# A change to a kernel

A Trainium2 kernel in raw Bass. Each change is traced through the code before it is run; then its result is given, and at the end why.

## The inputs

From the reference program:

~~~python
D_MODEL = 1024
BATCH = 1
SEQ = 256
DEPTH = 2
CTX_LEN = 256
GRID_W = 64
N_DIR = 2
N_BRANCH = 3
BRANCH_WIDTH = 512
RMS_EPS = 1e-6
NEG_INF = -1e30
RWKV_HEAD = 64
RWKV_HEADS = BRANCH_WIDTH // RWKV_HEAD
RWKV_DECAY_LORA = 64
RWKV_A_LORA = 64
RWKV_V_LORA = 32
RWKV_G_LORA = 128
RWKV_LNX_EPS = 64e-5
NA_HEAD = 64
NA_HEADS = BRANCH_WIDTH // NA_HEAD
NA_WIN_R = 8
NA_WIN_C = 16
NA_QC = 16
NA_BAND = NA_QC + NA_WIN_C
NA_NCB = GRID_W // NA_QC
MLSTM_HEADS = 4
MLSTM_DQK = 64
MLSTM_DV = BRANCH_WIDTH // MLSTM_HEADS
MLSTM_CHUNK = 64
GATE_CAP = 15.0
ROPE_ROT = MLSTM_DQK // 4
ROPE_BASE = 10000.0
N_EXPERTS = 64
TOP_K = 8
N_GROUPS = 8
TOPK_GROUPS = 4
D_EXPERT = 128
D_SHARED = 256
ROUTED_SCALE = 2.5
RWKV_COLS = 3 * BRANCH_WIDTH + N_DIR * RWKV_DECAY_LORA + N_DIR * RWKV_A_LORA + RWKV_G_LORA
NA_COLS = 3 * BRANCH_WIDTH
MLSTM_QK = MLSTM_HEADS * MLSTM_DQK
MLSTM_COLS = 2 * MLSTM_QK + 2 * BRANCH_WIDTH + 2 * N_DIR * MLSTM_HEADS
GATE_COLS = N_BRANCH * D_MODEL
~~~

The reference program's inputs, by name, type and shape:

~~~text
x: float32 [1, 256, 1024]
c: float32 [1, 1024]
ctx: float32 [1, 256, 1024]
c_ctx: float32 [1024]
w_ada: float32 [2, 1024, 6144]
b_ada: float32 [2, 6144]
norm1_g: float32 [2, 1024]
norm2_g: float32 [2, 1024]
w_in: float32 [2, 1024, 8080]
rw_mu: float32 [2, 1920]
rw_w0: float32 [2, 2, 512]
rw_w2: float32 [2, 2, 64, 512]
rw_a0: float32 [2, 2, 512]
rw_a2: float32 [2, 2, 64, 512]
rw_k_k: float32 [2, 512]
rw_k_a: float32 [2, 512]
rw_r_k: float32 [2, 8, 64]
rw_g2: float32 [2, 128, 512]
rw_lnx_g: float32 [2, 512]
rw_lnx_b: float32 [2, 512]
rw_v0: float32 [1, 512]
rw_v1: float32 [1, 512, 32]
rw_v2: float32 [1, 32, 512]
na_qn_g: float32 [2, 64]
na_kn_g: float32 [2, 64]
na_rpb: float32 [2, 8, 15, 31]
ml_i_bias: float32 [2, 2, 4]
ml_f_bias: float32 [2, 2, 4]
ml_norm_g: float32 [2, 512]
w_branch: float32 [2, 3, 512, 1024]
w_out: float32 [2, 1024, 1024]
moe_router: float32 [2, 1024, 64]
moe_bias: float32 [2, 64]
moe_w_gate: float32 [2, 64, 1024, 128]
moe_w_up: float32 [2, 64, 1024, 128]
moe_w_down: float32 [2, 64, 128, 1024]
sh_w_gate: float32 [2, 1024, 256]
sh_w_up: float32 [2, 1024, 256]
sh_w_down: float32 [2, 256, 1024]
~~~

## The kernel

This version passes the check below. Parts that the changes do not touch are left out, as marked.

~~~python
from contextlib import ExitStack
import numpy as np
import concourse.bass as bass
from concourse import mybir
F32 = mybir.dt.float32
U32 = mybir.dt.uint32
ALU = mybir.AluOpType
ACT = mybir.ActivationFunctionType
AX = mybir.AxisListType
P = 128
D = 1024
KD = D // P
SEQ = 256
CTX = 256
T = CTX + SEQ
DEPTH = 2
# ... lines 17 to 26 left out
E_ROUTED = 64
E_ALL = E_ROUTED + 2
TOP_K = 8
# ... lines 30 to 32 left out
SLOTS = 128
HALF = SLOTS // 2
HEAVY = (32, 8)
ROWS_AHEAD = (6, 7)
RING = 8
# ... lines 38 to 49 left out
    at = 0
# ... lines 51 to 59 left out
    at = 0
# ... lines 61 to 72 left out
        at, n = CST[name]
# ... lines 74 to 76 left out
    half = np.arange(P) // HD
# ... lines 78 to 106 left out
    row = np.arange(P)[:, None]
# ... lines 108 to 118 left out
    def __init__(self, sem, base=0):
        self.sem = sem
        self.base = base
    def at(self, n):
        return self.base + n
# ... lines 124 to 126 left out
    def __init__(self, nc):
        self.nc, self.free, self.used, self.count = nc, [], [], 0
    def signals(self, *names, fresh=False):
        out = []
        for n in names:
            self.count += 1
            if fresh or not self.free:
                s = Signal(self.nc.alloc_semaphore(f"{n}_{self.count}"))
            else:
                s = self.free.pop(0)
            if not fresh:
                self.used.append(s)
            out.append(s)
        return out
# ... lines 141 to 143 left out
    def cst(self, name, rows=P):
        at, n = CST[name]
        return self.cst_sb[0:rows, at:at + n]
    def par(self, l, name, rows=P):
        at, n = PAR[name]
# ... lines 149 to 154 left out
    at, g = {2: (1, "n1"), 3: (1, "n1"), 8: (4, "n2"), 9: (4, "n2")}[b]
    for s in range(2):
        last = dve.scalar_tensor_tensor(
            out=k.mod[:, l, s, b * 4:(b + 1) * 4], in0=k.mod[:, l, s, b * 4:(b + 1) * 4], scalar=1.0,
            in1=k.par(l, g)[:, b * 4 - at * KD:(b + 1) * 4 - at * KD], op0=ALU.add, op1=ALU.mult)
# ... lines 160 to 162 left out
AHEAD = tuple(sum(p) for p in PLAN)
# ... lines 164 to 177 left out
        last = pe.matmul(out, k.gate_ring[:, v % k.slots, c], h[:, c], start=c == 0, stop=c == KD - 1)
# ... lines 179 to 191 left out
def stage_start(nc, k, x, h, pr):
# ... lines 193 to 198 left out
    with ExitStack() as ctx:
        tmp = ctx.enter_context(nc.sbuf_tensor("start_tmp", [P, KD, T], F32))
        rstd = ctx.enter_context(nc.sbuf_tensor("start_rstd", [P, T], F32))
        ring = ctx.enter_context(nc.sbuf_tensor("ada_ring", [P, 2, KD, 512], F32))
        cv = ctx.enter_context(nc.sbuf_tensor("cv", [P, KD, 2], F32))
        sg = ctx.enter_context(nc.sbuf_tensor("cv_sig", [P, KD, 2], F32))
        row = ctx.enter_context(nc.sbuf_tensor("mod_row", [P, 2, P], F32))
        psS = ctx.enter_context(nc.psum_tensor("start_ps", [P, 512], F32))
        ps = ctx.enter_context(nc.psum_tensor("mod_ps", [P, 2, 512], F32))
        psT = ctx.enter_context(nc.psum_tensor("modT_ps", [P, ADA_FIRST, 512], F32))
        blocks = [pr[:, 0:8].rearrange("p a t -> p (a t)").rearrange("p (k n) -> p k n", k=KD),
                  pr[:, 8:16].rearrange("p a t -> p (a t)").rearrange("p (k n) -> p k n", k=KD), ring[:, 0], ring[:, 1]]
        with nc.Block(no_gpsimd_drain=True) as block:
            @block.sync
            def _(sp):
                sp.dma_start(cv[:], k.d_c).then_inc(cst_in.sem, 16)
                sp.dma_start(k.cst_sb[:], k.d_cst).then_inc(cst_in.sem, 16)
                sp.dma_start(k.par_sb[:], k.d_par).then_inc(cst_in.sem, 16)
                for i in range(2):
                    sp.dma_start(x[:, 4 * i:4 * i + 4], k.d_xin[:, 4 * i:4 * i + 4]).then_inc(x_in[i].sem, 16)
                for j in range(ADA_FIRST):
                    sp.dma_start(blocks[j], k.d_ada[0, j].rearrange("p (k n) -> p k n", k=KD)).then_inc(ada_in[j].sem, 16)
                load_projection(sp, k, 0, 0)
                load_projection(sp, k, 0, 1)
            @block.scalar
            def _(act):
# ... lines 225 to 238 left out
                for c in range(KD):
                    act.activation(h[:, c, 0:CTX], tmp[:, c, 0:CTX], ACT.Identity, scale=k.mod[:, 0, 0, KD + c:KD + c + 1],
                                   bias=k.mod[:, 0, 0, c:c + 1])
# ... lines 242 to 252 left out
                    pe.transpose(psT[:, j, 0:P], row[:, j % 2], k.cst("ident")).then_inc(turned.sem, 1)
# ... lines 254 to 285 left out
        for s, n in zip((cst_in, x_in0, x_in1, silu, zeroed, block_done, row_out, turned, ready, sq_done, sum_done, root_done,
                         scaled),
                        (48, 16, 16, 2, 1, ADA_FIRST, ADA_FIRST, ADA_FIRST, 1, KD, 1, 1, KD)):
# ... lines 289 to 302 stand in the diff
                if s * CTX >= t0:
                    cols = slice(s * CTX, (s + 1) * CTX)
                    yield (h[:, c, cols], tmp[:, c, cols], k.mod[:, l, s, 4 * KD + c:4 * KD + c + 1],
                           k.mod[:, l, s, 3 * KD + c:3 * KD + c + 1])
# ... lines 307 to 313 stand in the diff
                    act.activation(tmp[:, c, t0:T], x[:, c, t0:T], ACT.Square).then_inc(sq_done.sem, 1)
                act.wait_ge(sum_done.sem, sum_done.at(1))
                act.activation(rstd[:, t0:T], ps[:, 0:N], ACT.Ln, scale=1.0 / D, bias=k.cst("eps")[:, 0:1]
                               ).then_inc(logged.sem, 1)
                act.wait_ge(logged.sem, logged.at(1))
                act.activation(rstd[:, t0:T], rstd[:, t0:T], ACT.Exp, scale=-0.5).then_inc(root_done.sem, 1)
# ... lines 320 to 348 stand in the diff
    ada = ADA_BLOCKS if l == 0 else []
# ... lines 350 to 356 left out
    win_in, ada_in, ring = k.win_in, (ada0, ada1, ada2), k.win_ring
    with ExitStack() as ctx:
        ps = ctx.enter_context(nc.psum_tensor(f"win_ps{l}", [P, NB, 512], F32))
        psA = ctx.enter_context(nc.psum_tensor(f"win_psA{l}", [P, 512], F32))
        psT = ctx.enter_context(nc.psum_tensor(f"win_psT{l}", [P, 512], F32))
        if NA:
            aring = ctx.enter_context(nc.sbuf_tensor("ada_ring2", [P, 3, KD, 512], F32))
            row = ctx.enter_context(nc.sbuf_tensor("mod_row2", [P, 2, P], F32))
# ... lines 365 to 403 left out
                    pe.transpose(psT[:, 0:P], row[:, a % 2], k.cst("ident")).then_inc(ada_turned.sem, 1)
# ... lines 405 to 516 left out
    win_in, ring = k.win_in, k.win_ring
    late = {R_T + c for c in range(KC)} | {GD_T} | {16 + t for t in (*range(NQ_T, NQ_T + 4), MQ_T, MQ_T + 1, *range(MO_T, MO_T + 4))}
    def first(n):
        return CTX if n in late else 0
# ... lines 521 to 529 left out
    first_of, pair_of, ends, bank = [], [], [], 0
# ... lines 531 to 541 left out
        def sb(name, shape):
            return ctx.enter_context(nc.sbuf_tensor(f"win_{name}{l}", shape, F32))
        ps = ctx.enter_context(nc.psum_tensor(f"win_ps{l}", [P, NB, 512], F32))
# ... lines 545 to 548 left out
        tmp = sb("tmp", [P, 2, 3, 256])
# ... lines 550 to 575 left out
            def _(sp):
                sp.dma_start(k.d_h, h[:]).then_inc(h_saved.sem, 16)
                for j in range(2, NBLK):
                    sp.wait_ge(done.sem, done.at(block_end[j - 2]))
                    load_projection(sp, k, l, j)
                sp.wait_ge(h_saved.sem, h_saved.at(16))
# ... lines 582 to 613 left out
            def _(act):
                for u, (pair, j, m) in enumerate(units):
                    q, n = first_of[u], 4 * j + m
                    act.wait_ge(done.sem, done.at(q + 1))
                    if pair:
                        if pair_of[u] >= 2:
                            act.wait_ge(taken.sem, taken.at(pair_of[u] - 1))
                        act.activation(p1[:, pair_of[u] % 2], ps[:, q % NB, 0:256], ACT.Copy).then_inc(act_out.sem, 1)
                    else:
                        act.activation((pr if n < 16 else pn)[:, n % 16, first(n):T], ps[:, q % NB, first(n):T], ACT.Copy
                                       ).then_inc(act_out.sem, 1)
# ... lines 625 to 696 left out
    FIRST = 2
# ... lines 698 to 701 left out
        def sb(name, shape):
            return ctx.enter_context(nc.sbuf_tensor(f"na_{name}{l}", shape, F32))
        bias = sb("bias", [P, HEADS, 2, SEQ])
# ... lines 705 to 717 left out
        psS = ctx.enter_context(nc.psum_tensor(f"na_psS{l}", [P, 4, 512], F32))
        psT = ctx.enter_context(nc.psum_tensor(f"na_psT{l}", [P, 2, 4, P], F32))
# ... lines 720 to 727 left out
            def _(sp):
                for v in range(min(NF, FIRST)):
                    load_gate(sp, k, l, v)
                sp.dma_start(bias[:], k.d_nab[l].rearrange("p (h q n) -> p h q n", h=HEADS, q=2)
                             ).then_inc(bias_in.sem, 16)
                for v in range(FIRST, NF):
                    load_gate(sp, k, l, v)
                if NF:
                    for i, (a, b) in enumerate(((0, NF - 1), (NF - 1, NF))):
                        sp.wait_ge(k.ahead_out.sem, k.ahead_out.at(b))
                        sp.dma_start(k.d_gates[:, k.first_unit + a:k.first_unit + b, c0:T], k.gates[:, a:b]
                                     ).then_inc(saved.sem, 16)
                        sp.wait_ge(saved.sem, saved.at(16 * i + 16))
# ... lines 741 to 924 left out
        def sb(name, shape):
            return ctx.enter_context(nc.sbuf_tensor(f"ml_{name}{l}", shape, F32))
# ... lines 927 to 953 left out
        psT = pp("psT", [P, 2, 512])
        tri = mc[:, 0:2 * P].rearrange("p (d n) -> p d n", d=2)
        sel = mc[0:8, 2 * P:].rearrange("p (r n) -> p r n", r=8)
# ... lines 957 to 973 left out
            def _(sp):
                for v in range(k.slots):
                    load_gate(sp, k, l, v)
                sp.dma_start(mc[:], k.d_mlc).then_inc(cst_in.sem, 16)
                for v in range(k.slots, NF):
                    load_gate(sp, k, l, v)
                sp.wait_ge(k.ahead_out.sem, k.ahead_out.at(HEAD + MID))
                sp.dma_start(k.d_gates[:, u0:u0 + HEAD + MID, c0:T], k.gates[:, 0:HEAD + MID]).then_inc(saved.sem, 16)
                sp.wait_ge(saved.sem, saved.at(16))
                sp.wait_ge(k.ahead_out.sem, k.ahead_out.at(NF))
                sp.dma_start(k.d_gates[:, u0 + HEAD + MID:u0 + NF, c0:T], k.gates[:, HEAD + MID:NF]).then_inc(saved.sem, 16)
                sp.wait_ge(saved.sem, saved.at(32))
            @block.gpsimd
            def _(pool):
                for d in range(2):
                    pool.memset(w[:, d], 0.0)
                pool.memset(vml[:, :, :, P:MV], 1.0).then_inc(zeroed.sem, 1)
# ... lines 991 to 1231 left out
    FIRST = VS
# ... lines 1233 to 1241 left out
        def sb(name, shape):
            return ctx.enter_context(nc.sbuf_tensor(f"rf_{name}{l}", shape, F32))
# ... lines 1244 to 1254 left out
        ps = ctx.enter_context(nc.psum_tensor(f"rf_ps{l}", [P, 4, 512], F32))
# ... lines 1256 to 1333 left out
            def _(pool):
                for c in range(KC):
                    pool.wait_ge(shifted.sem, shifted.at(KS + c + 1))
                    pool.tensor_scalar(ka[:, c], pr[:, K_T + c], k.par(l, "ka")[:, c:c + 1], None, ALU.mult)
                    pool.wait_ge(kk_raw.sem, kk_raw.at(c + 1))
                    pool.tensor_scalar(pr[:, K_T + c], pr[:, K_T + c], oka[:, c:c + 1], None, ALU.mult
                                       ).then_inc(ka_done.sem, 1)
# ... lines 1341 to 1459 left out
    sem = [dict(zip(names, k.signals(*[f"scan{d}_{n}" for n in names]))) for d in range(2)]
# ... lines 1461 to 1466 left out
        def sb(name, shape):
            return [ctx.enter_context(nc.sbuf_tensor(f"sc_{name}{l}{d}", shape, F32)) for d in range(2)]
# ... lines 1469 to 1479 left out
        M = [[room[:, b, d] for d in range(2)] for b in range(2)]
# ... lines 1481 to 1487 left out
        ps = [ctx.enter_context(nc.psum_tensor(f"sc_ps{l}{d}", [P, 4, 512], F32)) for d in range(2)]
# ... lines 1489 to 1498 left out
        psU = [half(d, 2, 0) for d in range(2)]
        psS = [half(d, 2, 1) for d in range(2)]
# ... lines 1501 to 1733 left out
                    last.then_inc(sem[d]["turned"].sem, 1)
# ... lines 1735 to 1794 left out
    (y_sum, mean_ps, cen, sq_done, var_ps, logged, root_done, bon_ps, bon_out, scaled, affine, out_done, h_in) = k.signals(
        "ro_ysum", "ro_mean", "ro_centred", "ro_sq", "ro_var", "ro_log", "ro_root", "ro_bonus", "ro_bonus_out", "ro_scaled",
        "ro_affine", "ro_out", "ro_h_in")
    t0 = 0 if l == 0 else CTX
    N = T - t0
    with ExitStack() as ctx:
        def sb(name, n):
            return ctx.enter_context(nc.sbuf_tensor(f"ro_{name}{l}", [P, n, N], F32))
# ... lines 1803 to 1810 left out
            def _(sp):
                sp.dma_start(h[:, :, t0:T], k.d_h[:, :, t0:T]).then_inc(h_in.sem, 16)
                for v in range(NF):
                    load_gate(sp, k, l, v)
# ... lines 1815 to 1881 left out
def stage_merge(nc, k, l, pr, pn, x, h, late_gates, t0, x_source):
    N = T - t0
    (bw0, bw1, gw0, gw1, wo_in, x_in, g_done, g_out, y_done, y_out, merged, o_done, x_done, ahead_in0, ahead_in1) = k.signals(
        "mg_b_in0", "mg_b_in1", "mg_g_in0", "mg_g_in1", "mg_wo_in", "mg_x_in", "mg_gate", "mg_gate_out", "mg_y",
        "mg_y_out", "mg_merged", "mg_o", "mg_x", "mg_ahead_in0", "mg_ahead_in1")
# ... lines 1887 to 1892 left out
    with ExitStack() as ctx:
        ring = ctx.enter_context(nc.sbuf_tensor(f"mg_ring{l}", [P, 2, NG + NB, P], F32))
# ... lines 1895 to 1899 left out
        psY = ctx.enter_context(nc.psum_tensor(f"mg_psY{l}", [P, 3, 512], F32))
# ... lines 1901 to 2005 left out
def expert_units(l):
# ... lines 2007 to 2009 left out
    for u in range(n):
        pair = (u + 1) * pairs // n > u * pairs // n
# ... lines 2012 to 2018 stand in the diff
    NH, NP, NU, UNITS = expert_units(l)
# ... lines 2020 to 2028 stand in the diff
                     *[f"xp_st{j}" for j in range(OUT)], fresh=True)
    w_in, g_in, stored = loop[0:RING], loop[RING:RING + AHEAD], loop[RING + AHEAD:]
    (table, rows_clear, waited, turned, xt_out, xg_done, xs_done, xa_done, flipped, flip_out, y_done, out0, out1, next_list,
     next_ps, next_out) = k.signals("xp_table", "xp_clear", "xp_waited", "xp_turned", "xp_xt", "xp_gu", "xp_sig", "xp_act", "xp_flip",
                          "xp_flip_out", "xp_y", "xp_out0", "xp_out1", "xp_next", "xp_next_ps", "xp_next_out", fresh=True)
# ... lines 2034 to 2041 stand in the diff
        y = sb("y", [P, OUT, D])
# ... lines 2043 to 2048 left out
        number = sb("number", [P, N])
# ... lines 2050 to 2054 left out
        oh = sb("oh", [P, NE])
        sc = sb("sc", [P, NTT, NE])
# ... lines 2057 to 2059 left out
        best = sb("best", [P, NTT, 8])
        rep = sb("rep", [P, NTT, GROUPS])
# ... lines 2062 to 2074 stand in the diff
        sw = ring[:, RING - 2:RING]
        spare = ring[:, RING - 4:RING - 2].rearrange("p s c n -> p (s c n)")[:, KD * T:]
        eq = spare[:, 0:NTT * 4 * NE].rearrange("p (t j e) -> p t j e", t=NTT, j=4)
        gt = spare[:, NTT * 4 * NE:NTT * 4 * NE + NE]
# ... lines 2079 to 2093 stand in the diff
        psLow, psHigh = bank[:, 1, 0:NU], bank[:, 0, 0:NH]
        psH = bank[:, 2:4].rearrange("p q (c n) -> p q c n", n=P)
        psKey, psOrder = bank[:, 2, 0:NE], bank[0:1, 2, NE:2 * NE + 4]
        psCount = bank[:, 3, 0:NTT * NE].rearrange("p (t e) -> p t e", e=NE)
        psNext = (psG[:, 0, 3 * P:3 * P + NU], psG[:, 1, 3 * P:3 * P + NH])
        psU = (psG, psY)
# ... lines 2100 to 2103 left out
        def rows_free(r, u):
            return r * NU + (AHEAD if u < AHEAD else u + 1)
        def out_free(r, u):
            return r * (NU // OUT * 16) + u // OUT * 16 + 16
# ... lines 2108 to 2113 stand in the diff
            def loops(eng):
# ... lines 2115 to 2123 stand in the diff
                    sp.wait_ge(ht_moved.sem, ht_moved.at(16 * (tt + 1)))
                sp.wait_ge(order_out.sem, order_out.at(1))
                R = loops(sp)
                sp.wait_ge(rows_clear.sem, 1)
# ... lines 2128 to 2142 left out
            def _(pool):
                pool.memset(k.scratch[:, 0:1], 0.0).then_inc(y_done.sem, NU)
                pool.memset(k.scratch[:, 1:2], 0.0).then_inc(turned.sem, AHEAD)
                pool.memset(k.scratch[:, 2:3], 0.0).then_inc(out0.sem, 1)
# ... lines 2147 to 2154 stand in the diff
                    pool.sem_inc(waited.sem, 1)
                    pool.indirect_dma_start(xg[:, u % AHEAD], None, k.d_ht[0:N],
                                            bass.IndirectOffsetOnAxis(ap=tok[:, column(u)], axis=0),
                                            bounds_check=N - 1, oob_is_err=False).then_inc(g_in[u % AHEAD].sem, 16)
# ... lines 2159 to 2178 left out
            def list_products(pe, low, high, done):
                pe.matmul(low[0:HALF], lists[0:NE], oh[0:NE, 0:NU], start=True, stop=True)
                pe.matmul(low[HALF:P, NH:NU], lists[0:NE], oh[0:NE, NU:NU + NP], start=True, stop=True)
# ... lines 2182 to 2194 stand in the diff
                        for c in range(4):
# ... lines 2196 to 2201 stand in the diff
                        last = pe.matmul(psM[s * NE:(s + 1) * NE, tt * P:(tt + 1) * P], pick[:, tt], k.cst("ident"),
                                         start=True, stop=True)
                last.then_inc(mask_ps.sem, 1)
# ... lines 2205 to 2237 stand in the diff
                pe.wait_ge(order_out.sem, order_out.at(1))
# ... lines 2239 to 2247 left out
                with pe.Fori(0, R) as r:
# ... lines 2249 to 2273 left out
                        pe.transpose(psG[:, u % 2, 2 * P:3 * P], a[:, u % 2], k.cst("ident")).then_inc(flipped.sem, 1)
# ... lines 2275 to 2287 left out
                    for u in range(NU):
# ... lines 2289 to 2298 left out
                        if u == NEXT_PE:
                            list_products(pe, *psNext, next_ps.sem)
                    flip(NU - 1)
                    down(NU - 1)
# ... lines 2303 to 2309 stand in the diff
                        if tt >= 2:
                            act.wait_ge(ht_moved.sem, ht_moved.at(16 * (tt - 1)))
                        act.activation(ht[:, tt % 2, q * 4:q * 4 + 4], psH[:, q], ACT.Copy).then_inc(ht_out.sem, 1)
# ... lines 2313 to 2343 left out
            def _(dve):
                def windowed(part):
                    if part == 0:
                        dve.scalar_tensor_tensor(out=window[:], in0=rank[:], scalar=lo[:], in1=number[:],
                                                 op0=ALU.is_gt, op1=ALU.mult)
                        dve.drain()
                    else:
                        dve.scalar_tensor_tensor(out=window[:], in0=rank[:], scalar=hi[:], in1=window[:],
                                                 op0=ALU.is_le, op1=ALU.mult)
                        dve.drain()
# ... lines 2354 to 2360 left out
                def targets(out, low, high):
# ... lines 2362 to 2377 stand in the diff
                dve.drain()
# ... lines 2379 to 2417 left out
                dve.tensor_scalar(key[:], rank[:, N - 1:N], float(NE), k.cst("ecol"), ALU.mult, ALU.subtract)
                dve.drain()
# ... lines 2420 to 2429 stand in the diff
                dve.tensor_reduce(pos[:], gt, AX.X, ALU.add)
                dve.drain()
                dve.tensor_scalar(oh[:], col[:], pos[:], None, ALU.is_equal).then_inc(ordered.sem, 1)
# ... lines 2433 to 2435 left out
                dve.tensor_scalar(lo[:], far[:], FAR, k.cst("upper")[:, 1:2], ALU.mult, ALU.add)
# ... lines 2437 to 2445 stand in the diff
                dve.tensor_scalar(cmax[:, 3:4], psOrder[:, NE:NE + 1], float(HEAVY[l]), None, ALU.is_gt)
# ... lines 2447 to 2450 left out
                dve.drain()
# ... lines 2452 to 2457 stand in the diff
                dve.wait_ge(list_ps.sem, list_ps.at(1))
                targets(dst, psLow, psHigh)
# ... lines 2460 to 2497 left out
                with dve.Fori(0, R) as r:
# ... lines 2499 to 2535 left out
                    for j in range(OUT):
# ... lines 2537 to 2543 stand in the diff
            s.advance(n)
def stage_combine(nc, k, l, x, t0, gj, h=None, pr=None):
    N = T - t0
    NTT = N // P
    SL, PER = 8, 2
    NG = TOP_K // PER
# ... lines 2550 to 2554 left out
    diag_done, summed, mixed, turned, x_done, out_done = k.signals(
        "cb_diag", "cb_summed", "cb_mixed", "cb_turned", "cb_x", "cb_out")
    sq_done, sum_done, root_done, scaled, h_done, x_saved = k.signals(
# ... lines 2558 to 2561 left out
    with ExitStack() as ctx:
# ... lines 2563 to 2565 left out
        if norm:
# ... lines 2567 to 2569 left out
            tmp = ctx.enter_context(nc.sbuf_tensor(f"cn_tmp{l}", [P, 2, KD, P], F32))
            rstd = ctx.enter_context(nc.sbuf_tensor(f"cn_rstd{l}", [P, 2, P], F32))
# ... lines 2572 to 2574 left out
        ps = ctx.enter_context(nc.psum_tensor(f"cb_ps{l}", [P, 2, KD, P], F32))
        d_y = k.d_y.rearrange("(t p g j) n -> t g p j n", p=P, g=NG, j=PER)
        with nc.Block(no_gpsimd_drain=True) as block:
# ... lines 2578 to 2597 left out
            if norm:
                @block.scalar
                def _(act):
# ... lines 2601 to 2603 left out
                    def root(tt):
# ... lines 2605 to 2607 left out
                        act.activation(rstd[:, tt % 2], psN[:, tt % 2, 0:P], ACT.Sqrt, scale=1.0 / D,
                                       bias=k.cst("eps")[:, 0:1]).then_inc(root_done.sem, 1)
                    def modulate(tt, end):
                        act.wait_ge(scaled.sem, scaled.at(tt + 1))
                        s = tt * P // CTX
                        for c in range(end):
                            last = act.activation(h[:, c, tt * P:(tt + 1) * P], tmp[:, tt % 2, c], ACT.Identity,
                                                  scale=k.mod[:, l + 1, s, KD + c:KD + c + 1],
# ... lines 2616 to 2657 left out
                        dve.tensor_scalar(diag[:, tt * NP + i], k.cst("ident"), gj[:, n:n + 1], None, ALU.mult
                                          ).then_inc(diag_done.sem, 1)
# ... lines 2660 to 2724 left out
def hybrid_backbone_kernel(nc, d):
# ... lines 2726 to 2728 left out
    k.d_rt, k.d_moe, k.d_out = d["rt"], d["moe"], d["out"]
# ... lines 2730 to 2733 left out
    k.d_ht = nc.dram_tensor("h_rows", (T, D), F32).ap()
    k.d_y = nc.dram_tensor("y_rows", (T * TOP_K, D), F32).ap()
    with ExitStack() as top:
        def keep(name, shape, dt=F32):
# ... lines 2738 to 2740 left out
        k.mod = keep("mod", [P, DEPTH, 2, 6 * KD])
        k.scratch = keep("scratch", [P, 8])
        k.silu = keep("cv_silu", [P, KD, 2])
# ... lines 2744 to 2750 stand in the diff
        for l in range(DEPTH):
            t0 = 0 if l < DEPTH - 1 else CTX
            with ExitStack() as lay:
                pr = lay.enter_context(nc.sbuf_tensor(f"pr{l}", [P, 16, T], F32))
                h = lay.enter_context(nc.sbuf_tensor(f"h1_{l}", [P, KD, T], F32))
                with ExitStack() as mix:
                    vna = mix.enter_context(nc.sbuf_tensor(f"vna{l}", [P, 4, C], F32))
                    vml = mix.enter_context(nc.sbuf_tensor(f"vml{l}", [P, 4, ML_HEADS, MV], F32))
                    with nc.sbuf_tensor(f"win_ring{l}", [P, 2, KD, 512], F32) as win_ring:
# ... lines 2760 to 2772 left out
                with ExitStack() as rw:
# ... lines 2774 to 2784 left out
                    stage_rwkv_readout(nc, k, l, pr, kk, g, sg, h, late_gates)
# ... lines 2786 to 2798 stand in the diff
def layout(i):
# ... lines 2800 to 2803 left out
    def wt(w, cols=None):
# ... lines 2805 to 2843 left out
    row, col = t // GRID_W, t % GRID_W
# ... lines 2845 to 2851 left out
    rt = np.concatenate([a["moe_router"].reshape(DEPTH, KD, P, E_ROUTED).transpose(0, 2, 1, 3).reshape(DEPTH, P, -1),
# ... lines 2853 to 2876 left out
~~~

## The check

Each version is built for the chip and then run in the instruction-level simulator with its race detector on. The run must end, and the outputs must be finite and agree with the reference within bounds. A version can fail by a data race, a semaphore race, a deadlock, NaN or inf, wrong values, a read of memory that it has not written, or a refusal by the build. The simulator fills memory that was never written with NaN and refuses most reads of bytes that still belong to an earlier tile.

## Change 1, to the kernel above

~~~diff
--- before.py
+++ after.py
@@ -289,14 +289,38 @@
             s.advance(n)
         for s in ada_in:
             s.advance(16)
-def stage_norm(nc, k, l, x, h, t0, wr):
-    sq_done, pair_done, sum_done, logged, root_done, scaled, h_done = k.signals(
-        "norm_sq", "norm_pair", "norm_sum", "norm_log", "norm_root", "norm_scaled", "norm_h")
+class Routing:
+    def __init__(self, nc, ctx, l):
+        def sb(name, shape):
+            return ctx.enter_context(nc.sbuf_tensor(f"rt_{name}{l}", shape, F32))
+        self.wr = sb("wr", [P, KD + 1, E_ROUTED])
+        self.xt = sb("xt", [P, 2, KD, SLOTS])
+        self.tri = sb("tri", [E_ROUTED, 2, E_ROUTED])
+        self.col = sb("col", [P, E_ROUTED])
+        self.eid = sb("eid", [E_ROUTED, 1])
+        self.psT = ctx.enter_context(nc.psum_tensor(f"xp_psT{l}", [P, 2, KD, SLOTS], F32))
+        spread = self.xt[:].rearrange("p s c n -> p (s c n)")
+        self.bank = self.psT[:].rearrange("p s (q c) n -> p (s q) (c n)", q=2)
+        N = T - (0 if l < DEPTH - 1 else CTX)
+        self.one, self.mT, self.base = (spread[:, j * T:j * T + N] for j in range(3))
+        self.segments = [j for j in range(2) if j * CTX >= T - N]
+        self.halves = [slice(j * E_ROUTED, (j + 1) * E_ROUTED) for j in range(len(self.segments))]
+        self.rest = spread[:, 3 * T:]
+def stage_norm(nc, k, l, x, h, t0, rt, xg, sw):
+    sq_done, pair_done, sum_done, logged, root_done, scaled = k.signals(
+        "norm_sq", "norm_pair", "norm_sum", "norm_log", "norm_root", "norm_scaled")
+    clear, cleared, weighted, biased, scored, score_scaled = k.signals(
+        "rt_clear", "rt_cleared", "rt_weighted", "rt_biased", "rt_scores_ps", "rt_scaled")
     N = T - t0
+    segments, halves = rt.segments, rt.halves
+    M = len(segments) * E_ROUTED
+    psScore, psBias = rt.bank[:, 1, 0:N], rt.bank[:, 0, 0:1]
     BY_DVE = 2
     with ExitStack() as ctx:
         tmp = ctx.enter_context(nc.sbuf_tensor(f"norm_tmp{l}", [P, KD, T], F32))
         rstd = ctx.enter_context(nc.sbuf_tensor(f"norm_rstd{l}", [P, T], F32))
+        wrs = ctx.enter_context(nc.sbuf_tensor(f"rt_wrs{l}", [P, KD, M], F32))
+        bias = ctx.enter_context(nc.sbuf_tensor(f"rt_bias{l}", [P, 1], F32))
         ps = ctx.enter_context(nc.psum_tensor(f"norm_ps{l}", [P, 512], F32))
         def parts(c):
             for s in range(2):
@@ -307,7 +331,12 @@
         with nc.Block(no_gpsimd_drain=True) as block:
             @block.sync
             def _(sp):
-                sp.dma_start(wr[:], k.d_rt[l].rearrange("p (c n) -> p c n", n=E_ROUTED)).then_inc(k.wr_in.sem, 16)
+                sp.dma_start(rt.wr[:], k.d_rt[l].rearrange("p (c n) -> p c n", n=E_ROUTED)).then_inc(k.wr_in.sem, 16)
+                sp.dma_start(sw, k.d_moe[l, E_ROUTED:E_ALL].rearrange("a p (c n) -> p a c n", n=P)
+                             ).then_inc(k.sw_in.sem, 16)
+                sp.wait_ge(clear.sem, clear.at(1))
+                sp.dma_start(xg[:, 1:], xg[:, 0:1].broadcast_to([P, ROWS_AHEAD[l] - 1, D])).then_inc(cleared.sem, 16)
+                sp.wait_ge(cleared.sem, cleared.at(16))
             @block.scalar
             def _(act):
                 for c in range(KD):
@@ -320,29 +349,71 @@
                 for c in range(KD - BY_DVE):
                     act.wait_ge(scaled.sem, scaled.at(c + 1))
                     for out, src, scale, shift in parts(c):
-                        last = act.activation(out, src, ACT.Identity, scale=scale, bias=shift)
-                    last.then_inc(h_done.sem, 1)
+                        act.activation(out, src, ACT.Identity, scale=scale, bias=shift)
+                act.wait_ge(score_scaled.sem, score_scaled.at(len(segments)))
+                for j, half in enumerate(halves):
+                    score = rt.mT[half, j * CTX:(j + 1) * CTX]
+                    act.activation(score, score, ACT.Sigmoid, bias=bias[half])
+            @block.gpsimd
+            def _(pool):
+                pool.memset(xg[:, 0], 0.0).then_inc(clear.sem, 1)
+                pool.wait_ge(k.wr_in.sem, k.wr_in.at(16))
+                for half, seg in zip(halves, segments):
+                    pool.tensor_tensor(wrs[:, :, half], rt.wr[:, 0:KD],
+                                       k.mod[:, l, seg, 4 * KD:5 * KD].unsqueeze(2).broadcast_to([P, KD, E_ROUTED]),
+                                       ALU.mult).then_inc(weighted.sem, 1)
             @block.vector
             def _(dve):
                 for c in range(0, KD, 2):
                     dve.wait_ge(sq_done.sem, sq_done.at(c + 2))
-                    dve.tensor_tensor(tmp[:, c, t0:T], tmp[:, c, t0:T], tmp[:, c + 1, t0:T], ALU.add
-                                      ).then_inc(pair_done.sem, 1)
+                    dve.tensor_tensor(tmp[:, c, t0:T], tmp[:, c, t0:T], tmp[:, c + 1, t0:T], ALU.add)
+                    if c % 4 == 2:
+                        dve.drain()
+                        dve.tensor_tensor(tmp[:, c - 2, t0:T], tmp[:, c - 2, t0:T], tmp[:, c, t0:T], ALU.add
+                                          ).then_inc(pair_done.sem, 1)
+                NE, EMPTY = E_ROUTED, float(N * TOP_K)
+                dve.memset(rt.one, 1.0)
+                dve.tensor_scalar(rt.eid[:], k.cst("ecol", NE), float(NE - 1), None, ALU.add)
+                dve.drain()
+                dve.tensor_tensor_scan(rt.base, rt.one, rt.one, 0.0, ALU.mult, ALU.add)
+                dve.drain()
+                dve.tensor_scalar(rt.col[:], rt.base[:, 0:NE], -1.0, None, ALU.add)
+                dve.drain()
+                for s in range(2):
+                    dve.tensor_scalar(rt.tri[:, s], rt.col[0:NE], rt.eid[:], None, ALU.is_gt)
+                dve.tensor_scalar(rt.base, rt.base, -float(TOP_K), EMPTY + TOP_K, ALU.mult, ALU.add)
+                dve.wait_ge(biased.sem, biased.at(1))
+                dve.tensor_copy(bias[0:M], psBias[0:M])
                 dve.wait_ge(root_done.sem, root_done.at(1))
                 for c in range(KD):
                     dve.tensor_tensor(tmp[:, c, t0:T], x[:, c, t0:T], rstd[:, t0:T], ALU.mult).then_inc(scaled.sem, 1)
                 dve.drain()
                 for c in range(KD - BY_DVE, KD):
                     for out, src, scale, shift in parts(c):
-                        last = dve.tensor_scalar(out, src, scale, shift, ALU.mult, ALU.add)
-                    last.then_inc(h_done.sem, 1)
+                        dve.tensor_scalar(out, src, scale, shift, ALU.mult, ALU.add)
+                dve.wait_ge(scored.sem, scored.at(1))
+                for j, half in enumerate(halves):
+                    cols = slice(j * CTX, (j + 1) * CTX)
+                    dve.tensor_tensor(rt.mT[half, cols], psScore[half, cols], rstd[half, t0 + j * CTX:t0 + (j + 1) * CTX],
+                                      ALU.mult).then_inc(score_scaled.sem, 1)
             @block.tensor
             def _(pe):
-                for c in range(0, KD, 2):
-                    pe.wait_ge(pair_done.sem, pair_done.at(c // 2 + 1))
-                    last = pe.matmul(ps[:, 0:N], k.cst("ones"), tmp[:, c, t0:T], start=c == 0, stop=c == KD - 2)
+                pe.wait_ge(k.wr_in.sem, k.wr_in.at(16))
+                for half, seg in zip(halves, segments):
+                    for c in range(KD):
+                        last = pe.matmul(psBias[half], rt.wr[:, c], k.mod[:, l, seg, 3 * KD + c:3 * KD + c + 1],
+                                         start=c == 0, stop=c == KD - 1)
+                last.then_inc(biased.sem, 1)
+                for c in range(0, KD, 4):
+                    pe.wait_ge(pair_done.sem, pair_done.at(c // 4 + 1))
+                    last = pe.matmul(ps[:, 0:N], k.cst("ones"), tmp[:, c, t0:T], start=c == 0, stop=c == KD - 4)
                 last.then_inc(sum_done.sem, 1)
-        for s, n in zip((sq_done, pair_done, sum_done, logged, root_done, scaled, h_done), (KD, KD // 2, 1, 1, 1, KD, KD)):
+                pe.wait_ge(weighted.sem, weighted.at(len(segments)))
+                for c in range(KD):
+                    last = pe.matmul(psScore[0:M], wrs[:, c], x[:, c, t0:T], start=c == 0, stop=c == KD - 1)
+                last.then_inc(scored.sem, 1)
+        for s, n in zip((sq_done, pair_done, sum_done, logged, root_done, scaled, clear, cleared, weighted, biased, scored,
+                         score_scaled), (KD, 2, 1, 1, 1, KD, 1, 16, len(segments), 1, 1, len(segments))):
             s.advance(n)
 def stage_projection(nc, k, l, h, pr, pn, vna, vml):
     NBLK, NB = 10, 6
@@ -2012,7 +2083,7 @@
         units.append((pair, sum(x[0] == pair for x in units), e))
         e += 1 + pair
     return heavy, pairs, n, units
-def stage_moe(nc, k, l, x, t0, gj, ring, h, wr):
+def stage_moe(nc, k, l, x, t0, gj, ring, h, rt, xg):
     N = T - t0
     NTT = N // P
     NE, GS = E_ROUTED, E_ROUTED // GROUPS
@@ -2020,9 +2091,9 @@
     AHEAD = ROWS_AHEAD[l]
     EMPTY = float(N * TOP_K)
     user = [u for u, (pair, n, e) in enumerate(UNITS) for s in range(1 + pair)]
-    (sw_in, scored, score_out, picked, mask_ps, mask_out, rank_ps, keyed, key_ps, ordered, order_ps, order_out,
+    (scored, score_out, picked, mask_ps, mask_out, rank_ps, keyed, key_ps, ordered, order_ps, order_out,
      ht_ps, ht_out, ht_moved, gu_done, sig_done, act_done, d_done, x_done, listed, list_ps, count_ps, gj_done) = k.signals(
-        "sh_w_in", "rt_scores_ps", "rt_scores", "rt_picked", "rt_mask_ps", "rt_mask", "rt_nth_ps", "rt_keys",
+        "rt_scores_ps", "rt_scores", "rt_picked", "rt_mask_ps", "rt_mask", "rt_nth_ps", "rt_keys",
         "rt_keys_ps", "rt_ordered", "rt_order_ps", "rt_order", "ht_ps", "ht_out", "ht_moved", "sh_gu", "sh_sig", "sh_act",
         "sh_down", "sh_x", "rt_listed", "rt_list_ps", "rt_count_ps", "rt_gj")
     loop = k.signals(*[f"xp_w{j}" for j in range(RING)], *[f"xp_g{j}" for j in range(AHEAD)],
@@ -2034,8 +2105,7 @@
     with ExitStack() as ctx:
         def sb(name, shape, dt=F32):
             return ctx.enter_context(nc.sbuf_tensor(f"rt_{name}{l}", shape, dt))
-        xg = sb("xg", [P, AHEAD, D])
-        xt = sb("xt", [P, 2, KD, SLOTS])
+        xt, tri, col, eid, wr = rt.xt, rt.tri, rt.col, rt.eid, rt.wr
         sg = sb("sg", [P, 2, P])
         a = sb("a", [P, 2, P])
         aT = sb("aT", [P, 2, SLOTS])
@@ -2062,13 +2132,10 @@
         msk = sb("msk", [P, NTT, GROUPS])
         neg = sb("neg", [P, NTT, GROUPS])
         tot = sb("tot", [P, NTT])
-        tri = sb("tri", [NE, 2, NE])
-        col = sb("col", [P, NE])
         dg = sb("dg", [NE, NE])
         key = sb("key", [P, 1])
         pos = sb("pos", [P, 1])
         far = sb("far", [P, 1])
-        eid = sb("eid", [NE, 1])
         over = sb("over", [NE, 4])
         cmax = sb("cmax", [1, 8])
         unused = sb("unused", [1, OUT, 16])
@@ -2079,15 +2146,13 @@
         ht = y[:, 0:2].rearrange("p s (c n) -> p s c n", n=P)
         sgs = y[:, 2].rearrange("p (j n) -> p j n", j=2)
         acts = y[:, 3].rearrange("p (j n) -> p j n", j=2)
-        spread = xt[:].rearrange("p s c n -> p (s c n)")
-        one, mT, base = (spread[:, j * T:j * T + N] for j in range(3))
-        sel = spread[:, 3 * T:3 * T + NTT * NE].rearrange("p (t e) -> p t e", e=NE)
-        cut = spread[:, 3 * T + NTT * NE:3 * T + 2 * NTT * NE].rearrange("p (t e) -> p t e", e=NE)
+        one, mT, base = rt.one, rt.mT, rt.base
+        sel = rt.rest[:, 0:NTT * NE].rearrange("p (t e) -> p t e", e=NE)
+        cut = rt.rest[:, NTT * NE:2 * NTT * NE].rearrange("p (t e) -> p t e", e=NE)
         top = a[:].rearrange("p s n -> p (s n)")[:, 0:NTT * GROUPS * 8].rearrange("p (t q j) -> p t q j", q=GROUPS, j=8)
-        psT = ctx.enter_context(nc.psum_tensor(f"xp_psT{l}", [P, 2, KD, SLOTS], F32))
+        psT, bank = rt.psT, rt.bank
         psG = ctx.enter_context(nc.psum_tensor(f"xp_psG{l}", [P, 2, 512], F32))
         psY = ctx.enter_context(nc.psum_tensor(f"xp_psY{l}", [P, 2, 512], F32))
-        bank = psT[:].rearrange("p s (q c) n -> p (s q) (c n)", q=2)
         psS = bank[:, 0, 0:NTT * NE].rearrange("p (t e) -> p t e", e=NE)
         psNth = bank[:, 0, 0:N]
         psM = bank[:, 1, 0:N]
@@ -2108,6 +2173,7 @@
         def column(u):
             pair, n, e = UNITS[u]
             return slice(NH + n, NH + n + 1) if pair else slice(n, n + 1)
+        FIRST, LISTS = (5, 3) if l == 0 else (6, 14)
         NEXT_AT = 2
         NEXT_PE = 16
         with nc.Block(no_gpsimd_drain=True) as block:
@@ -2115,9 +2181,7 @@
                 return eng.value_load(passes[0:1, 0:1], min_val=1, max_val=T // SLOTS)
             @block.sync
             def _(sp):
-                sp.dma_start(sw, k.d_moe[l, E_ROUTED:E_ALL].rearrange("a p (c n) -> p a c n", n=P)
-                             ).then_inc(sw_in.sem, 16)
-                for tt in range(NTT):
+                for tt in range(2):
                     sp.wait_ge(ht_out.sem, ht_out.at(2 * (tt + 1)))
                     sp.dma_start(k.d_ht[tt * P:(tt + 1) * P], ht[:, tt % 2].rearrange("p c n -> p (c n)")
                                  ).then_inc(ht_moved.sem, 16)
@@ -2147,8 +2211,11 @@
                 pool.memset(k.scratch[:, 3:4], 0.0).then_inc(out1.sem, 1)
                 for j in range(OUT):
                     pool.dma_start(unused[:, j], k.d_par[0:1, 0:16]).then_inc(stored[j].sem, 16)
-                pool.memset(xg[:], 0.0).then_inc(rows_clear.sem, 1)
-                pool.wait_ge(rows_clear.sem, 1)
+                pool.memset(k.scratch[:, 5:6], 0.0).then_inc(rows_clear.sem, 1)
+                for tt in range(2, NTT):
+                    pool.wait_ge(ht_out.sem, ht_out.at(2 * (tt + 1)))
+                    pool.dma_start(k.d_ht[tt * P:(tt + 1) * P], ht[:, tt % 2].rearrange("p c n -> p (c n)")
+                                   ).then_inc(ht_moved.sem, 16)
                 pool.wait_ge(ht_moved.sem, ht_moved.at(16 * NTT))
                 def gather(r, u):
                     pool.wait_ge(turned.sem, rows_free(r, u))
@@ -2182,13 +2249,11 @@
                 pe.matmul(high[HALF:P], lists[NE:P], oh[NE:P, 0:NH], start=True, stop=True).then_inc(done, 1)
             @block.tensor
             def _(pe):
-                pe.wait_ge(k.wr_in.sem, k.wr_in.at(16))
                 for tt in range(NTT):
-                    for c in range(KD):
-                        last = pe.matmul(psS[:, tt], h[:, c, t0 + tt * P:t0 + (tt + 1) * P], wr[:, c],
-                                         start=c == 0, stop=c == KD - 1)
+                    half = rt.halves[tt * P // CTX]
+                    last = pe.transpose(psS[:, tt], rt.mT[half, tt * P:(tt + 1) * P], k.cst("ident")[half, half])
                 last.then_inc(scored.sem, 1)
-                for tt in range(NTT):
+                def turn_h(tt):
                     for q in range(2):
                         if tt:
                             pe.wait_ge(ht_out.sem, ht_out.at(2 * tt - 1 + q))
@@ -2196,6 +2261,13 @@
                             last = pe.transpose(psH[:, q, c], h[:, q * 4 + c, t0 + tt * P:t0 + (tt + 1) * P],
                                                 k.cst("ident"))
                         last.then_inc(ht_ps.sem, 1)
+                def shared_in(j, q, c):
+                    return pe.matmul(psU[j][:, q, 0:N], sw[:, j, q * KD + c], h[:, c, t0:T], start=c == 0, stop=c == KD - 1)
+                turn_h(0)
+                turn_h(1)
+                pe.wait_ge(k.sw_in.sem, k.sw_in.at(16))
+                for c in range(FIRST):
+                    shared_in(0, 0, c)
                 pe.wait_ge(picked.sem, picked.at(1))
                 for tt in range(NTT):
                     for s in range(2):
@@ -2205,33 +2277,36 @@
                 pe.wait_ge(mask_out.sem, mask_out.at(1))
                 pe.matmul(psNth, tri[:].rearrange("p s e -> p (s e)"), mT[0:NE], start=True, stop=True
                           ).then_inc(rank_ps.sem, 1)
+                pe.wait_ge(ht_out.sem, ht_out.at(4))
+                pe.wait_ge(keyed.sem, keyed.at(1))
+                pe.matmul(psKey, k.cst("ones", NE), dg[:], start=True, stop=True).then_inc(key_ps.sem, 1)
+                shared_in(0, 0, FIRST)
+                pe.wait_ge(ordered.sem, ordered.at(1))
+                pe.matmul(psOrder[:, 0:NE], eid[:], oh[0:NE], start=True, stop=True)
+                pe.matmul(psOrder[:, NE:NE + 4], k.cst("ones", NE)[:, 0:1], over[:], start=True, stop=True
+                          ).then_inc(order_ps.sem, 1)
+                for c in range(FIRST + 1, KD):
+                    shared_in(0, 0, c)
+                pe.wait_ge(order_out.sem, order_out.at(1))
+                for tt in range(2, NTT):
+                    turn_h(tt)
+                    for c in range(4 * (tt - 2), 4 * (tt - 1)):
+                        last = shared_in(0, 1, c)
+                for c in range(4 * (NTT - 2), KD):
+                    last = shared_in(0, 1, c)
+                last.then_inc(gu_done.sem, 1)
                 pe.wait_ge(ht_out.sem, ht_out.at(2 * NTT))
                 for tt in range(NTT):
                     last = pe.matmul(psCount[:, tt], mT[0:NE, tt * P:(tt + 1) * P], tri[:, 0], start=True, stop=True)
                 last.then_inc(count_ps.sem, 1)
-                pe.wait_ge(sw_in.sem, sw_in.at(16))
-                def shared_in(j, q, c):
-                    return pe.matmul(psU[j][:, q, 0:N], sw[:, j, q * KD + c], h[:, c, t0:T], start=c == 0, stop=c == KD - 1)
-                for c in range(4):
-                    shared_in(0, 0, c)
-                pe.wait_ge(keyed.sem, keyed.at(1))
-                pe.matmul(psKey, k.cst("ones", NE), dg[:], start=True, stop=True).then_inc(key_ps.sem, 1)
-                for c in range(4, KD if l else 6):
-                    shared_in(0, 0, c)
-                pe.wait_ge(ordered.sem, ordered.at(1))
-                pe.matmul(psOrder[:, 0:NE], eid[:], oh[0:NE], start=True, stop=True)
-                pe.matmul(psOrder[:, NE:NE + 4], k.cst("ones", NE)[:, 0:1], over[:], start=True, stop=True
-                          ).then_inc(order_ps.sem, 1)
-                for c in range(KD if l else 6, KD):
-                    shared_in(0, 0, c)
-                for c in range(KD):
-                    last = shared_in(0, 1, c)
-                last.then_inc(gu_done.sem, 1)
                 for c in range(KD):
                     shared_in(1, 0, c)
+                    if c == LISTS:
+                        pe.wait_ge(listed.sem, listed.at(1))
+                        list_products(pe, psLow, psHigh, list_ps.sem)
                 for c in range(KD):
                     last = shared_in(1, 1, c)
-                    if c == (0 if l == 0 else KD - 2):
+                    if c == LISTS - KD:
                         pe.wait_ge(listed.sem, listed.at(1))
                         list_products(pe, psLow, psHigh, list_ps.sem)
                 last.then_inc(gu_done.sem, 1)
@@ -2303,7 +2378,7 @@
             @block.scalar
             def _(act):
                 act.wait_ge(scored.sem, scored.at(1))
-                act.activation(sc[:], psS, ACT.Sigmoid).then_inc(score_out.sem, 1)
+                act.activation(sc[:], psS, ACT.Copy).then_inc(score_out.sem, 1)
                 for tt in range(NTT):
                     for q in range(2):
                         act.wait_ge(ht_ps.sem, ht_ps.at(2 * tt + q + 1))
@@ -2362,16 +2437,6 @@
                     dve.tensor_scalar(out[0:HALF], low[0:HALF], -1.0, EMPTY, ALU.mult, ALU.add)
                     dve.tensor_scalar(out[HALF:P, NH:NU], low[HALF:P, NH:NU], -1.0, EMPTY, ALU.mult, ALU.add)
                     return dve.tensor_scalar(out[HALF:P, 0:NH], high[HALF:P], -1.0, EMPTY, ALU.mult, ALU.add)
-                dve.memset(one, 1.0)
-                dve.tensor_scalar(eid[:], k.cst("ecol", NE), float(NE - 1), None, ALU.add)
-                dve.drain()
-                dve.tensor_tensor_scan(base, one, one, 0.0, ALU.mult, ALU.add)
-                dve.drain()
-                dve.tensor_scalar(col[:], base[:, 0:NE], -1.0, None, ALU.add)
-                dve.drain()
-                for s in range(2):
-                    dve.tensor_scalar(tri[:, s], col[0:NE], eid[:], None, ALU.is_gt)
-                dve.tensor_scalar(base, base, -float(TOP_K), EMPTY + TOP_K, ALU.mult, ALU.add)
                 dve.wait_ge(score_out.sem, score_out.at(1))
                 for tt in range(NTT):
                     dve.tensor_tensor(sel[:, tt], sc[:, tt], wr[:, KD], ALU.add)
@@ -2420,10 +2485,6 @@
                 dve.tensor_scalar(dg[:], k.cst("ident", NE)[:, 0:NE], key[0:NE], None, ALU.mult).then_inc(keyed.sem, 1)
                 for j, most in enumerate((HALF, SLOTS, 2 * SLOTS, 3 * SLOTS)):
                     dve.tensor_scalar(over[:, j:j + 1], rank[0:NE, N - 1:N], float(most), None, ALU.is_gt)
-                dve.wait_ge(rank_ps.sem, rank_ps.at(1))
-                dve.tensor_tensor(number[:], base, psNth, ALU.subtract)
-                dve.drain()
-                dve.tensor_tensor(number[:], number[:], mT, ALU.mult)
                 dve.wait_ge(key_ps.sem, key_ps.at(1))
                 dve.tensor_scalar(gt, psKey, key[:], None, ALU.is_gt)
                 dve.drain()
@@ -2437,9 +2498,6 @@
                 dve.tensor_scalar(inc[:], inc[:], float(HALF), None, ALU.add)
                 dve.drain()
                 dve.tensor_scalar(hi[:], lo[:], float(HALF), None, ALU.add)
-                dve.drain()
-                windowed(0)
-                windowed(1)
                 dve.wait_ge(order_ps.sem, order_ps.at(1))
                 dve.tensor_copy(perm[:], psOrder[:, 0:NE])
                 dve.tensor_scalar(cmax[:, 0:3], psOrder[:, NE + 1:NE + 4], 0.0, None, ALU.is_gt)
@@ -2452,6 +2510,13 @@
                 dve.tensor_scalar(cmax[:, 6:7], cmax[:, 5:6], 1.0, None, ALU.add)
                 dve.drain()
                 dve.tensor_copy(passes[:], cmax[:, 6:7]).then_inc(order_out.sem, 1)
+                dve.wait_ge(rank_ps.sem, rank_ps.at(1))
+                dve.tensor_tensor(number[:], base, psNth, ALU.subtract)
+                dve.drain()
+                dve.tensor_tensor(number[:], number[:], mT, ALU.mult)
+                dve.drain()
+                windowed(0)
+                windowed(1)
                 for j in range(HALF // 8):
                     last = eight(j)
                 last.then_inc(listed.sem, 1)
@@ -2537,7 +2602,7 @@
                         dve.wait_ge(stored[j].sem, (r + 1) * (NU // OUT * 16) + 16)
                     dve.tensor_copy(dst[:], nxt[:])
                     dve.tensor_scalar(tok[:], nxt[:], 3, None, ALU.logical_shift_right).then_inc(table.sem, 1)
-        for s, n in zip((k.wr_in, sw_in, scored, score_out, picked, mask_ps, mask_out, rank_ps, keyed, key_ps, ordered,
+        for s, n in zip((k.wr_in, k.sw_in, scored, score_out, picked, mask_ps, mask_out, rank_ps, keyed, key_ps, ordered,
                          order_ps, order_out, ht_ps, ht_out, ht_moved, gu_done, sig_done, act_done, d_done, x_done, listed,
                          list_ps, count_ps, gj_done),
                         (16, 16) + (1,) * 11 + (2 * NTT, 2 * NTT, 16 * NTT, 2, 2, 2, KD, KD, 1, 1, 1, 1)):
@@ -2744,7 +2809,7 @@
         k.win_in = k.signals("win_in0", "win_in1", fresh=True)
         k.ahead_in = k.signals(*[f"ahead_in{j}" for j in range(4)], fresh=True)
         k.ahead_done, k.ahead_out = k.signals("ahead_done", "ahead_out", fresh=True)
-        (k.wr_in,) = k.signals("rt_w_in", fresh=True)
+        k.wr_in, k.sw_in = k.signals("rt_w_in", "sh_w_in", fresh=True)
         pn = keep("pn", [P, 16, T])
         x = pn[:, NK_T:NK_T + KD]
         gj = [keep(f"gj{l}", [P, (T if l < DEPTH - 1 else CTX) // P * TOP_K]) for l in range(DEPTH)]
@@ -2786,13 +2851,15 @@
                     k.end_stage()
                 stage_merge(nc, k, l, pr, pn, x, h, late_gates, t0, k.d_x if l else k.d_xin)
                 k.end_stage()
-            with nc.sbuf_tensor(f"rt_wr{l}", [P, KD + 1, E_ROUTED], F32) as wr, \
-                    nc.sbuf_tensor(f"moe_ring{l}", [P, RING, 3 * KD, P], F32) as ring:
+            with ExitStack() as ffn:
+                rt = Routing(nc, ffn, l)
+                ring = ffn.enter_context(nc.sbuf_tensor(f"moe_ring{l}", [P, RING, 3 * KD, P], F32))
+                xg = ffn.enter_context(nc.sbuf_tensor(f"rt_xg{l}", [P, ROWS_AHEAD[l], D], F32))
                 h = ring[:, RING - 4:RING - 2].rearrange("p s c n -> p (s c n)")[:, 0:KD * T].rearrange(
                     "p (c t) -> p c t", c=KD)
-                stage_norm(nc, k, l, x, h, t0, wr)
+                stage_norm(nc, k, l, x, h, t0, rt, xg, ring[:, RING - 2:RING])
                 k.end_stage()
-                stage_moe(nc, k, l, x, t0, gj[l], ring, h, wr)
+                stage_moe(nc, k, l, x, t0, gj[l], ring, h, rt, xg)
                 k.end_stage()
         stage_combine(nc, k, DEPTH - 1, x, CTX, gj[DEPTH - 1])
         k.end_stage()
~~~

### Trace

1. Hunks in order.
 - New `Routing`: `wr`, `xt`, `tri`, `col`, `eid` and the four-bank `psT` now span both stages.
 - `stage_norm`: adds the `sw` load, an `xg` clear, `wrs`, `bias`, and scores in `psScore` (bank 1) and `psBias` (bank 0). The pair adds become a four-way tree, and `h_done` goes.
 - `stage_moe` signature and semaphores: `k.sw_in` is kept, and buffers come from `rt`.
 - Sync loop: cut to `range(2)`. Pool moves the later `ht` tiles and no longer clears `xg`.
 - PE: transposes scores out of `mT`, reorders `turn_h`, the shared matmuls, `psKey`, `psOrder` and the lists.
 - ACT: Sigmoid becomes Copy.
 - DVE: constants go to the norm stage, and `number`/`windowed` move after `order_out`.
 - Top level: one `ExitStack` for the layer.

2. Shapes. Layer 0: N=512, segments [0,1], halves 0:64 and 64:128, M=128. Layer 1: N=256, T-N=256, segments [1], halves [0:64], M=64. `spread` has 2048 columns; three strips use 1536 and `rest` has 512. `sel` and `cut` need 2*4*64 = 512. They fit exactly.

3. Does the tree sum eight squares? DVE at c=2 adds tmp3 into tmp2, drains (covering tmp0 as well), adds tmp2 into tmp0 and signals 1. c=6 does the same on tmp4 and signals 2. PE reads c=0 after 1 and c=4 after 2, with `stop=c == KD - 4`. The advance is 2. DVE overwrites tmp only after `root_done`, which follows `sum_done`. Closed.

4. Is the score algebra the same? `wrs` is router times `mod[4*KD..]` and the bias is router times `mod[3*KD..]`, the very scale and shift that `parts` uses. `psScore` multiplies raw `x`, and DVE multiplies by `rstd`, at t0=256 for layer 1. The ones-matmul makes `rstd` equal on all partitions. ACT adds the bias inside Sigmoid. Values agree.

5. Who writes before reading in the norm stage? Pool and PE wait `k.wr_in`. `bias` is copied after `biased`, and a drain and `score_scaled` lie between it and ACT. PE may write bank 1 while DVE reads bank 0, which is a different bank. The norm stage holds 5 PSUM banks and the expert stage 4+2+2 = 8.

6. `xg`: Pool clears row 0, `clear` reaches 1, and the DMA spreads `xg[:, 0:1]` to rows 1 onward, so source and destination are disjoint. Sync waits 16. `sw` lands in ring slots 6 and 7 while `h` lies in 4 and 5; PE waits `k.sw_in` in the next stage. DVE reads `wr[:, KD]` there after the norm stage's `wr_in` waits and the block's end.

7. Space: the norm stage adds tmp 16 KiB, rstd 2 KiB and wrs 4 KiB. The expert stage holds `y` and its many work tiles beside the same `xg`, `xt` and ring, as before. The whole sum cannot be formed from the printed lines.

8. Score transposes: tt=0,1 take rows 0:64, tt=2,3 rows 64:128, and all write `psS` in bank 0. The Trainium skill's PSUM page says different row tiles must not write one bank at the same time, and that this can raise a collision. Between tt=1 and tt=2 no wait stands. `list_products` keeps its rows 64:128 product in another bank. This is a possible hardware collision; whether the check sees it is not shown by the code.

9. Bank 2 is shared by `psH`, `psKey` and `psOrder`. PE waits `ht_out` 4 before `psKey`, so ACT has finished tiles 0 and 1. `ordered` follows DVE's read of `psKey`. `turn_h(2)` follows `order_out`, which comes after the `psOrder` reads. `psCount` in bank 3 follows `ht_out` 2*NTT = 8. These close.

10. Lists. Layer 0: LISTS=3 fires at c==3 of `shared_in(1, 0)`, and LISTS-KD=-5 never fires. Layer 1: 14 never fires in the first loop, and 6 fires in the second. Each is issued once, after `listed`, when DVE has read `psNth`. PE needs no later result to reach `listed`, and what DVE needs of PE for it, `order_ps` and `rank_ps` among it, is sent earlier. No cycle appears.

11. `ht` slots, layer 0, NTT=4. Sync: wait `ht_out` 2, move tile 0, wait `ht_moved` 16; wait `ht_out` 4, move tile 1 (slot 1), wait `ht_moved` 32. Pool: wait `ht_out` 6, move tile 2, wait `ht_out` 8, move tile 3. ACT before tile 2 waits `ht_moved.at(16 * (tt - 1))` = 16, and before tile 3 it waits 32.

12. Is tile 1's move complete before Pool issues tile 2's? `ht_out` 6 comes from ACT, which has waited only for 16, that is tile 0. The PE side of tile 2 waits `order_out` and `ht_out` 3 and 4. `order_out` comes from DVE's routing chain, whose printed waits never name `ht_moved`. Pool's preceding lines are memsets and `stored` moves. Nothing waits for 32 before Pool's tile 2 move.

13. So tile 1's increments (sync queue) and tile 2's (Pool queue) can both be pending above 16. The wait at 32 in ACT can be met by 16 from tile 0 and any mix of the two. ACT then writes `ht[:, 1]` with tile 3 while tile 1's DMA may still read it. The Trainium skill's DMA page warns of exactly this: two DMAs in flight on one semaphore can fill each other's count, and issue order gives no completion order. The old loop waited after every move on one engine; the Pool loop has no such wait.

14. Could later waits repair it? Pool's wait for 64 counts all four moves and protects the gathers only. ACT's and sync's waits at 32 stay ambiguous. Layer 1 has NTT=2, so Pool's loop is empty and the fault is absent there.

15. Weighing. The ambiguous `ht_moved` wait exists by structure in layer 0, though in time tile 1's move would normally end well before `order_out`, and values would likely be right. The row-tile sharing of bank 0 comes earlier but depends on whether it is modelled. The forecast is a semaphore race on `ht_moved`, with a bank conflict as second candidate; a pass needs a detector that judges only the observed order.

Verdict before the run: it fails with a semaphore race (chance of passing: 36 in 100).

### Result

The version failed with a data race.

~~~text
PsumBankConflict: PSUM bank conflict (core 0): PE WRITE(xp_psT0) and the earlier PE WRITE(xp_psT0) both use PSUM bank 0, partitions 0-31, and nothing orders them: the earlier instruction is PE instruction #4390 and engine PE is only synchronized with PE instructions through #4388. PSUM collision: two Tensor Engine matmuls from different row tiles (stationary operands at SBUF partitions 0 and 64, tiling mode 64x128) write the same PSUM bank quadrant (partitions 0-127 and 0-127) without ordering. The PE array runs different row tiles of one tiling mode concurrently; on trn2 this is NRT error 1004 (PSUM_COLLISION) at 4 or more fp32 columns per matmul and silently wrong sums at 1-2 columns.
Prior Instruction I-10846 :  PE Matmult out=[dt.float32@xp_psT0_set+64:[[2048, 128], [1, 64]]] in=[dt.float32@cst_set:[[2889, 64], [1, 64]], dt.float32@rt_xt0_set+640:[[2048, 64], [1, 128]]] start_tensor_calc=True stop_tensor_calc=True is_transpose=True tile_size=(64, 128) tile_position=(0, 0) 
Current Instruction I-10847 :  PE Matmult out=[dt.float32@xp_psT0_set+128:[[2048, 128], [1, 64]]] in=[dt.float32@cst_set+184960:[[2889, 64], [1, 64]], dt.float32@rt_xt0_set+131840:[[2048, 64], [1, 128]]] start_tensor_calc=True stop_tensor_calc=True is_transpose=True tile_size=(64, 128) tile_position=(64, 0) 
~~~

## Trying a fix

Step 8 found it: #4390 is the tt=1 transpose from partition 0 (I-10846), I-10847 the tt=2 one from partition 64, both in bank 0. Each half needs its own bank; bank 1 is idle until `picked`. The `ht_moved` ambiguity of steps 12 and 13 needs a Pool wait.

~~~diff
--- before.py
+++ after.py
@@ -2154,5 +2154,5 @@
         psG = ctx.enter_context(nc.psum_tensor(f"xp_psG{l}", [P, 2, 512], F32))
         psY = ctx.enter_context(nc.psum_tensor(f"xp_psY{l}", [P, 2, 512], F32))
-        psS = bank[:, 0, 0:NTT * NE].rearrange("p (t e) -> p t e", e=NE)
+        psS = bank[:, 0:len(rt.halves), 0:2 * NE]
         psNth = bank[:, 0, 0:N]
         psM = bank[:, 1, 0:N]
@@ -2215,4 +2215,5 @@
                 for tt in range(2, NTT):
                     pool.wait_ge(ht_out.sem, ht_out.at(2 * (tt + 1)))
+                    pool.wait_ge(ht_moved.sem, ht_moved.at(16 * tt))
                     pool.dma_start(k.d_ht[tt * P:(tt + 1) * P], ht[:, tt % 2].rearrange("p c n -> p (c n)")
                                    ).then_inc(ht_moved.sem, 16)
@@ -2252,5 +2253,6 @@
                 for tt in range(NTT):
                     half = rt.halves[tt * P // CTX]
-                    last = pe.transpose(psS[:, tt], rt.mT[half, tt * P:(tt + 1) * P], k.cst("ident")[half, half])
+                    last = pe.transpose(psS[:, tt // 2, tt % 2 * NE:(tt % 2 + 1) * NE],
+                                        rt.mT[half, tt * P:(tt + 1) * P], k.cst("ident")[half, half])
                 last.then_inc(scored.sem, 1)
                 def turn_h(tt):
@@ -2379,5 +2381,5 @@
             def _(act):
                 act.wait_ge(scored.sem, scored.at(1))
-                act.activation(sc[:], psS, ACT.Copy).then_inc(score_out.sem, 1)
+                act.activation(sc[:].rearrange("p (s t) e -> p s (t e)", t=2), psS, ACT.Copy).then_inc(score_out.sem, 1)
                 for tt in range(NTT):
                     for q in range(2):
~~~

Rows 0:64 now write bank 0 only and rows 64:128 bank 1 only. ACT copies both banks in tile order, and `psM` enters bank 1 only after `picked`, which follows that copy. Pool issues tile 2's move after count 32 and tile 3's after 48, so no increment fills another's wait, and no cycle arises. The risks are a left-out use of `psS`, the two-bank operand, and a fault later in the run that the first message hid. Chance of passing: 80 in 100.

The patched version stopped with an error in the simulator.

~~~text
RuntimeError: Attempt to update semaphore #125 ada_in2_26 in software dma but it must start at 0 and instead its value is 112
~~~

### A second try, on top of the first

The first try's bank conflict no longer shows; another fault that it hid does. The message says that a software DMA updates semaphore #125, `ada_in2_26`, whose value is 112 where 0 is needed. `k.signals` without `fresh` takes used semaphores from `free`, and `ht_moved` is taken so. In layer 0 Pool adds to `ht_moved` after sync's two moves have added 32; 112 likely is a base of 80 plus 32. Pool's other printed DMA signals, `g_in` and `stored`, are fresh. The change's Pool line `).then_inc(ht_moved.sem, 16)` set it off. Pool's moves need a fresh semaphore of their own, one for the kernel since only layer 0 has them. `ht_moved` then counts sync's 32 alone, which also removes the ambiguity of steps 12 and 13 without the first try's added wait.

~~~diff
--- before.py
+++ after.py
@@ -2215,8 +2215,9 @@
                 for tt in range(2, NTT):
                     pool.wait_ge(ht_out.sem, ht_out.at(2 * (tt + 1)))
-                    pool.wait_ge(ht_moved.sem, ht_moved.at(16 * tt))
                     pool.dma_start(k.d_ht[tt * P:(tt + 1) * P], ht[:, tt % 2].rearrange("p c n -> p (c n)")
-                                   ).then_inc(ht_moved.sem, 16)
-                pool.wait_ge(ht_moved.sem, ht_moved.at(16 * NTT))
+                                   ).then_inc(k.ht_late.sem, 16)
+                pool.wait_ge(ht_moved.sem, ht_moved.at(32))
+                if NTT > 2:
+                    pool.wait_ge(k.ht_late.sem, k.ht_late.at(16 * (NTT - 2)))
                 def gather(r, u):
                     pool.wait_ge(turned.sem, rows_free(r, u))
@@ -2608,5 +2609,5 @@
                          order_ps, order_out, ht_ps, ht_out, ht_moved, gu_done, sig_done, act_done, d_done, x_done, listed,
                          list_ps, count_ps, gj_done),
-                        (16, 16) + (1,) * 11 + (2 * NTT, 2 * NTT, 16 * NTT, 2, 2, 2, KD, KD, 1, 1, 1, 1)):
+                        (16, 16) + (1,) * 11 + (2 * NTT, 2 * NTT, 32, 2, 2, 2, KD, KD, 1, 1, 1, 1)):
             s.advance(n)
 def stage_combine(nc, k, l, x, t0, gj, h=None, pr=None):
@@ -2812,5 +2813,5 @@
         k.ahead_in = k.signals(*[f"ahead_in{j}" for j in range(4)], fresh=True)
         k.ahead_done, k.ahead_out = k.signals("ahead_done", "ahead_out", fresh=True)
-        k.wr_in, k.sw_in = k.signals("rt_w_in", "sh_w_in", fresh=True)
+        k.wr_in, k.sw_in, k.ht_late = k.signals("rt_w_in", "sh_w_in", "ht_late", fresh=True)
         pn = keep("pn", [P, 16, T])
         x = pn[:, NK_T:NK_T + KD]
~~~

`k.ht_late` starts at 0, and Pool alone adds to it, twice in layer 0. Pool waits for the full 32 on it and 32 on `ht_moved` before gathering. ACT's waits at 16 and 32 count sync's moves only, and the advance of 32 matches both layers. The risks are one more semaphore in a total that is not printed, a left-out wait for 64 on `ht_moved`, and a later fault still hidden. Chance of passing: 80 in 100.

The patched version passed the check.

The run confirms that the patched version as a whole passes; it was not run on a chip. The patch cures the faults: each row tile of the score transposes has its own bank, and Pool's moves have their own semaphore. It adds no wait between the transposes and keeps Pool's moves, at the price of one more kernel-long semaphore. No run tested the removal of the `ht_moved` ambiguity alone. The base of 80 remains an inference.

## Why change 1 failed

The first rule stands in the message and in the Trainium skill's PSUM page: different row tiles of one tiling mode must not write one bank × quadrant together. Before the change the score matmuls contracted all 128 partitions (`h[:, c, ...]`, `wr[:, c]`), so there was one row tile. Layer 1 uses only partitions 0:64. A chip would be harmed: the page measured error 1004 at 4 or more fp32 columns, and here there are 64. This kernel was not run on a chip.

The second rule is in the second message and, worded for any DMA, in the skill's DMA page: a software DMA's semaphore has to be 0 at its first such use. The check applies it to a software DMA, one issued from Pool. Before the change sync issued every `ht` move, so Pool never raised the recycled `ht_moved`.

The trace in hindsight. Step 8 found the exact pair, then left it as "a possible hardware collision; whether the check sees it is not shown by the code", and step 15 put it second. That assumed the checker might ignore a documented chip error. The stated check runs a race detector, and the pair occurs on every schedule and before any `ht` move, so it should have ranked first.

Steps 11 to 14 describe a separate weakness: tile 2's increment is ordered neither after ACT's wait for 32 nor after tile 1's increments which that wait should count. By the code this is a semaphore race, but no run reported it, since the first run stopped earlier and both tries removed it.

The trace followed the order of those increments and did not ask where `ht_moved` comes from. It is a recycled signal that sync has already raised, and that is what stopped the second run.

To carry over. When full-height matmuls become 64-row matmuls or transposes, list each one's start partition beside its output bank. Two different row tiles of one tiling mode in one bank × quadrant with nothing ordering them are a fault to rank first, even on the one PE queue. When a DMA moves to Pool, check also that its semaphore is still 0 when Pool's first DMA on it raises it. A recycled semaphore, or one that another queue has already raised, may not be.
